# A change to a kernel

A Trainium2 kernel in raw Bass. Each change is traced through the code before it is run; then its result is given, and at the end why.

## The inputs

From the reference program:

~~~python
D_MODEL = 1024
BATCH = 1
SEQ = 1024
DEPTH = 1
SSM_WIDTH = D_MODEL // 2
SSM_GROUP = 16
SSM_GROUPS = SSM_WIDTH // SSM_GROUP
SSM_STATE = 64
SSM_CHUNK_MAX = 512
DT_MIN = 1e-3
DT_MAX = 1e-1
ATTN_HEADS = 8
HEAD_DIM = 64
ATTN_WIDTH = ATTN_HEADS * HEAD_DIM
IDX_HEADS = 8
IDX_DIM = 64
IDX_SCALE = (IDX_HEADS * IDX_DIM) ** -0.5
TOPK_MAX = 256
Q_BLOCK = 128
RMS_EPS = 1e-6
IN_WIDTHS = (
    SSM_WIDTH,
    SSM_WIDTH,
    ATTN_WIDTH,
    HEAD_DIM,
    HEAD_DIM,
    ATTN_WIDTH,
    IDX_HEADS * IDX_DIM,
    IDX_DIM,
    IDX_HEADS,
    D_MODEL,
    D_MODEL,
)
IN_COLS = sum(IN_WIDTHS)
IN_SPLITS = tuple(int(s) for s in np.cumsum(IN_WIDTHS)[:-1])
D_MIX = 2 * D_MODEL
D_ATT = D_MIX // 2
ATT_HEAD_DIM = 64
ATT_HEADS = D_ATT // ATT_HEAD_DIM
ATT_STEPS = 128
DILATIONS = (1, 4, 16)
D_SSM = D_MIX - D_ATT
SSM_HEAD_DIM = 64
SSM_HEADS = D_SSM // SSM_HEAD_DIM
SSM_GROUPS_2 = 2
SSM_STATE_2 = 128
CONV_WIDTH = 4
CHUNK = 128
NORM_EPS = 1e-5
def setup_inputs(seed=0):
    out = dict(first_inputs(seed))
    for name, value in second_inputs(seed + 1).items():
        if name != "x":
            out[name + "_2"] = value
    return out
def setup_inputs(seed=0):
    import zlib
    import numpy as np
    out = dict(_drawn_inputs(seed))
    spreads = {}
    factors = {'norm_g': 8.0,
     'b_mod': 8.0,
     'a_re': 64.0,
     'a_im': 64.0,
     'b_re': 64.0,
     'b_im': 64.0,
     'c_re': 64.0,
     'c_im': 64.0,
     'log_dt': 64.0,
     'b_glu': 50.274,
     'conv_b_2': 3.46,
     'ln_b_2': 2.676}
    for name, (base, spread) in spreads.items():
        noise = np.random.default_rng([zlib.crc32(name.encode()), seed]).standard_normal(out[name].shape)
        drawn = base * np.exp(spread * noise) if base else spread * noise
        out[name] = __import__('jax').numpy.asarray(drawn.astype(out[name].dtype))
    for name, factor in factors.items():
        out[name] = (out[name] * factor).astype(out[name].dtype)
    return out
~~~

## The kernel

This version passes the check below. Parts that the changes do not touch are left out, as marked.

~~~python
from contextlib import ExitStack
import numpy as np
import concourse.bass as bass
from concourse import mybir
F32 = mybir.dt.float32
BF16 = mybir.dt.bfloat16
ALU = mybir.AluOpType
ACT = mybir.ActivationFunctionType
AX_X = mybir.AxisListType.X
P = 128
SEQ = 1024
D = 1024
KD = D // P
NT = SEQ // P
LOADW = 4096
# ... lines 16 to 24 left out
TOPK = 256
IDX_SCALE = 512.0 ** -0.5
ATTN_SCALE = 0.125
RMS_EPS = 1e-6
NORM_EPS = 1e-5
HEADS2 = 16
RES = 4
RUN = P // RES
FAR = 7 * RUN
WINDOW = FAR + 2 * P
CHUNK = 128
CONV_TILES = 12
ALPHA = 2.0 ** 0.25
SLOPES = [2.0 ** (-8.0 * (h + 1) / HEADS2) for h in range(HEADS2)]
BIG = 1.0e30
CAUSAL_FILL = -1.0e37
TAKEN = -3.0e38
TAKEN_LIMIT = -2.0e38
ROUND = 1.5 * 2.0 ** 23
TWO_PI = 2.0 * np.pi
PI2_A = 6.28125
PI2_B = float(np.float32(0.0019350051879882812))
PI2_C = TWO_PI - PI2_A - PI2_B
SIN_SCALE = 6.2831845
HALF_PI = float(np.float32(np.pi / 2))
def prefix(sizes):
    at, out = 0, {}
    for name, n in sizes:
        out[name] = slice(at, at + n)
        at += n
    return out, at
PARAMS, NPARAM = prefix([
    ("c", 8), ("normg", 8), ("bshift", 8), ("bscale", 8),
    ("ar", 16), ("ai", 16), ("ldt", 16), ("br", 256), ("bi", 256), ("cr", 256), ("ci", 256),
    ("dskip", 16), ("bglu", 8),
    ("convw", 48), ("convb", 12), ("dtb", 16), ("alog", 16), ("dskip2", 16), ("attg", 8), ("ssmg", 8)])
EARLY_PARAMS = 32
CONSTS, NCONST = prefix([
    ("ident", 128), ("ones", 128), ("tri", 128), ("step", 256), ("ahead_fill", 128), ("ahead_big", 128)])
def weight_plan():
    loads = ["qi", "q", "xa", "za", "ga0", "ga1", "gb0", "glu",
             "zb", "ao", "gb1", "gate0", "gate1", "bo", "out0", "out1", "xbc0", "xbc1", "xbc2", "zs0", "zs1"]
# ... lines 67 to 72 stand in the diff
EARLY_PAIR = 4
BETWEEN_TURNS = {4 * n + 2 * share: (EARLY_PAIR + n, share) for n in range(4) for share in (FIRST_HALF, SECOND_HALF)}
CHANNELS = (8, 10, 0, 1, 2, 3, 9, 11, 4, 5, 6, 7)
TURNED = [p for p, ch in enumerate(CHANNELS) if ch < 10]
OUT_ORDER = [(f"out{c}", 4 * half + t) for half in range(2) for c in range(2) for t in range(4)]
FIRST_ORDER = [("small", 0), ("small", 2), ("qi", 0), ("qi", 2), ("small", 1), ("small", 3), ("small", 4), ("small", 5),
               ("qi", 1), ("qi", 3)]
SMALL_COLS = 216
NORM_PARTS = ((0, 2), (2, 4), (4, 8))
MOD_ORDER = (0, 2, 1, 3)
MOD_COLS = 128
WARM_PRODUCTS = 10
def unit_plan():
    count = {"small": 6, "glu": 16, "ao": 16, "bo": 16, "gate0": 1, "gate1": 1}
    for j in range(8):
        count[f"pair{j}"] = len(PAIR_UNITS)
    units, first = [], {}
    for name in ["small"] + LOADS:
        first[name] = len(units)
        units += [(name, i) for i in range(count.get(name, 8))]
    units[0:len(FIRST_ORDER)] = FIRST_ORDER
    a = first["out0"]
    units[a:a + 16] = OUT_ORDER
    a = first["xbc0"]
    units[a:a + 4] = [("xbc0", i) for i in (0, 2, 1, 3)]
    a = first["xbc1"]
    first = {name: u + 3 * (u >= a) for name, u in first.items()}
    first["dt"] = a
    units[a:a] = [("dt", i) for i in range(3)]
    a = first["xbc2"]
    first = {name: u + (u >= a) for name, u in first.items()}
    first["sums"] = a
    units[a:a] = [("sums", 0)]
    return units, first
UNITS, FIRST = unit_plan()
WHOLE = {"small", "qi", "q", "gate0", "gate1"}
SPLIT_LOADS = [n for n in LOADS if n not in WHOLE]
LOW, HIGH = 0, 1
PRODUCTS = ((LOW, HIGH), (HIGH, LOW), (HIGH, HIGH))
WIDE_BANKS = 4
SPILLED = ("ga0", "ga1", "gb0", "gb1")
BESIDE = ((2, 2, 4), (4, 1, 4), (4, 1, 4), (4, 1, 4))
# ... lines 115 to 118 left out
def beside(b, place):
    start = FIRST["xa"] + 2 + sum(sum(n) for n in BESIDE[:b]) + sum(BESIDE[b][:place])
    end = FIRST["glu"] if place == 3 else start + BESIDE[b][place]
    return range(start, end)
def unit_bank(u):
    if UNITS[u][0] in ("gb1", "gate0", "gate1"):
        return 0
    if UNITS[u][0] in ("q", "zs0", "zs1"):
        return u % 2
    if UNITS[u][0] == "xa":
        return UNITS[u][1] % WIDE_BANKS
    if UNITS[u][0][:4] == "pair":
        return UNITS[u][1] % 2 if UNITS[u][0] == "pair0" else 0
    return (u + 2) % WIDE_BANKS
def bank_before(u):
    for v in range(u - 1, -1, -1):
        if unit_bank(v) == unit_bank(u):
            return v
    return None
def layer_kernel(nc, x, mods, first_weights, loads, params, consts, rows, alibi, out, x2_dram, gates_dram, q_dram, sums_dram):
    ctx = ExitStack()
    with ctx:
        def sb(name, shape):
            return ctx.enter_context(nc.sbuf_tensor(name, shape, F32))
        def sem(name):
            return ctx.enter_context(nc.semaphore(name))
        W = sb("W", [P, 2, LOADW])
        hT = sb("hT", [P, KD, SEQ])
        arena = sb("arena", [P, 31744])
        pk = sb("pk", [P, NPARAM])
        ck = sb("ck", [P, NCONST])
        small = sb("small", [P, 2816])
        ps = ctx.enter_context(nc.psum_tensor("ps", [P, 8, BANK], F32))
        def area(a, n, pattern=None, **k):
            v = arena[:, a:a + n]
            return v.rearrange(pattern, **k) if pattern else v
        def par(name):
            return pk[:, PARAMS[name]]
        def con(name):
            return ck[:, CONSTS[name]]
        cursor = [0]
        def parts(v):
            b = v.bitcast(BF16)
            names = "abc"[:len(v.shape) - 2]
            lead = " ".join(names)
            return b.rearrange(f"p {lead} (n two) -> p {lead} n two", two=2)
        def low(v):
            b = parts(v)
            return b[:, :, LOW] if len(v.shape) == 2 else b[:, :, :, LOW]
# ... lines 168 to 173 stand in the diff
            v = small[:, cursor[0]:cursor[0] + n]
            cursor[0] += n
            return v.rearrange(pattern, **k) if pattern else v
        ident, tri, ones = con("ident"), con("tri"), con("ones")
        mod_sum = [[area(28672 + 768 * m + 384 * c, 384) for c in range(2)] for m in range(4)]
        csil_wide = area(15872, KD * MOD_COLS, "p (k n) -> p k n", k=KD)
        still = area(16896, 512)
        small_w = area(26944, KD * SMALL_COLS, "p (k n) -> p k n", k=KD)
        square_junk = [area(24064 + 512 * t, 512).bitcast(BF16) for t in range(4)]
        XR0 = area(0, 8192, "p (t d) -> p t d", t=NT)
        h_whole = [area(11776 + 1024 * k, 1024) for k in range(4)] + [area(19968 + 1024 * k, 1024) for k in range(4)]
        SC = area(0, 4608)
        qiT = area(4608, 4096, "p (f t) -> p f t", f=4)
        yaT = qiT
        qT1 = qiT
        gbT = area(0, 8192, "p (f t) -> p f t", f=KD)
        kiT = area(8704, 1024)
        vwT = area(25920, 1024)
        kT1 = area(9728, 1024)
        vw = area(10752, 1024, "p (t c) -> p t c", t=NT)
        U = area(11776, 4096, "p (g c) -> p g c", g=PAIRS)
        mT = area(11776, 8192, "p (f t) -> p f t", f=KD)
        zaT = area(19968, 4096, "p (f t) -> p f t", f=4)
        flags = area(30208, 1024)
        running = area(8704, 1024)
        q_stage = [area(27136 + 512 * s, 512) for s in range(2)]
        stage = [area(8704, 512), area(9216, 512), area(31232, 512)]
        zbT = area(24064, 4096, "p (f t) -> p f t", f=4)
        ybT = zbT
        relu_sl = [area(24064 + 1024 * s, 1024) for s in range(2)]
        tmp = [area(28160 + 512 * s, 512) for s in range(4)]
        XR = area(0, 8192, "p (t d) -> p t d", t=NT)
        gate = area(8704, 1024)
        frow = area(9728, 1024)
        bgate = area(19968, 1024)
        x2_junk = [area(20992 + 1024 * s, 1024) for s in range(2)]
        BH = area(15872, 1024, "p (r g s q) -> p r g s q", r=2, g=BATCH_PAIRS, s=SUB)
        CE = area(16896, 2048, "p (r g s q) -> p r g s q", r=2, g=BATCH_PAIRS, s=8)
        BT = area(18944, 1024, "p (r g m) -> p r g m", r=2, g=BATCH_PAIRS)
        TP = area(24064, 512, "p (g m) -> p g m", g=BATCH_PAIRS)
        cosT = area(24576, 1024)
        sinT = area(25600, 1024)
# ... lines 216 to 279 left out
        s_w = [sem(f"weights_loaded{i}") for i in range(2)]
# ... lines 281 to 343 left out
        s_spill = [sem(f"gate_stored{i}") for i in range(3)]
        s_qst = [sem(f"query_stored{i}") for i in range(2)]
        s_qback = sem("queries_back")
        s_back = [sem(f"{n}_gate_back") for n in ("first", "second")]
        s_ht2 = sem("second_hT_written")
        s_dtv = sem("dt_vector")
        s_dtw = sem("dt_weights_kept")
        s_dta = sem("dt_scalar")
        s_conv = sem("channels_convolved")
        s_silu = sem("channels_activated")
        s_ct = sem("channels_transposed")
        s_xs = sem("channels_placed")
        s_sums = sem("decay_sums_stored")
        s_rows = [sem(f"decay_rows_loaded{i}") for i in range(2)]
        s_cume = sem("decay_sums_copied")
        s_csb = sem("chunk_scores_made")
        s_cbm = sem("chunk_scores_masked")
        s_rel = sem("decay_differences_made")
        s_xg = sem("scaled_inputs_ready")
        s_dec = sem("decays_ready")
        s_mt = sem("masked_products_ready")
        s_yd = sem("chunk_outputs_made")
        s_yo = sem("chunk_outputs_read")
        s_gated = sem("chunks_gated")
        s_nrm = {n: [sem(f"{n}_{w}") for w in names] for n, names in
                 (("ssm", ("squares", "mean", "root", "inverse", "transposed", "placed")),
                  ("att", ("squares", "mean", "root", "inverse")))}
        s_alibi = sem("alibi_loaded")
        s_ln = [sem(f"layernorm_{w}") for w in ("var", "root", "row")]
        s_out = sem("output_stored")
        s_att = [{w: sem(f"att1_{w}") for w in ("scores", "biased", "exp", "inverse", "scaled", "transposed",
                                                "weighted", "read")},
                 {w: sem(f"att2_{w}") for w in ("scores", "biased", "exp", "inverse", "scaled", "transposed", "copied",
                                                "weighted", "read")}]
        s_att[0]["copied"] = [sem(f"att1_copied{x}") for x in range(2)]
        block = ctx.enter_context(nc.Block())
        def unit_end(name):
            return max(u for u, (load, _) in enumerate(UNITS) if load == name) + 1
        def conv_ready(ct):
            i = {0: 2, 1: 3}.get(ct, 2 * (ct % 4) + 1)
            return FIRST[f"xbc{ct // 4}"] + i + 1
        def turns_of(p):
# ... lines 386 to 395 stand in the diff
            q = u - FIRST["ga0"]
            return q % 2, q // 2
        def sc_at(i):
            return SC[:, 64 * i * (i + 1):64 * i * (i + 1) + P * (i + 1)]
        def turned(n):
            return n % KD, n // KD
        def mod_weights(m):
            return W[:, m, :] if m < 2 else hT[:, 4 * m - 8:4 * m - 4, :].rearrange("p k t -> p (k t)")
        items1 = [(i, j, i, j) for i in range(NT) for j in range(HEADS1 // 2)]
        items2 = [(j, i, i, j) for j in range(HEADS2 // 2) for i in range(NT)]
        def pair_gate(j):
            return mixA[:, j, :] if j else y2_sum
        def groups_of(items):
            g, out_ = 0, []
            for it in items:
                blocks, mine = it[2] + 1, []
                for b in range(0, blocks, 4):
                    mine.append((g, b, min(4, blocks - b)))
                    g += 1
                out_.append(mine)
            return out_
        groups1 = groups_of(items1)
        def products(groups, m):
            return groups[m][-1][0] + 1
        def far_keys(i):
            return RUN * i if i >= 2 else 0
        def far_turned(i):
            return RUN * (i - i % 2) if i >= 2 else 0
        def window(i):
            return far_keys(i) + P * min(i + 1, 2)
        def near_place(i, back):
            return (i + 1 + back) % 2
        V_TURNS = {0: (0, "far"), 1: (0, "near")}
        for j in range(1, 8):
            V_TURNS[8 * j - 2], V_TURNS[8 * j - 1] = (j, "far"), (j, "near")
        item_group, v_group, groups_made = {}, {}, []
        count = 0
        for n in range(len(items2) + 2):
            if 1 <= n <= len(items2):
                item_group[n - 1] = count
                count += 1
            if n in V_TURNS:
                v_group[n] = count
                count += 1
            groups_made.append(count)
        FREE_BANK = 6
        def apart(i, b0, x):
            return i >= FREE_BANK and b0 > 0 and x == 0
        def turned_bank(i, b0, x):
            return 0 if apart(i, b0, x) else 6 + x
        @block.sync
        def _(sp):
            def load(n):
                if LOADS[n] in ("gate1", "bo"):
                    sp.wait_ge(s_gsum, 1 if LOADS[n] == "gate1" else 2)
                elif LOADS[n] == "out0":
                    sp.wait_ge(s_unit, unit_end("gb1"))
                elif n >= 2:
# ... lines 454 to 460 stand in the diff
                    sp.wait_ge(s_dec, m - 1)
                row = sums_dram[16 * c + 8 * g:16 * c + 8 * g + 8, :].rearrange("h l -> (h l)").unsqueeze(0).to_broadcast([P, 1024])
                nc.sync.dma_start(sums_rows[m % 2].rearrange("p h l -> p (h l)"), row).then_inc(s_rows[m % 2], 16)
            nc.sync.dma_start(pk[:, 0:EARLY_PARAMS], params[:, 0:EARLY_PARAMS]).then_inc(s_par, 16)
            def tokens(part):
                t0, t1 = NORM_PARTS[part]
                nc.sync.dma_start(XR0[:, t0:t1, :], x[t0 * P:t1 * P].rearrange("(t p) d -> p t d", p=P))\
                    .then_inc(s_x[part], 16)
            tokens(0)
            tokens(1)
            nc.sync.dma_start(ck[:, 0:256], consts[:, 0:256]).then_inc(s_con, 16)
            for m in MOD_ORDER[:2]:
                nc.sync.dma_start(mod_weights(m), mods[m]).then_inc(s_modw[m], 16)
            nc.sync.dma_start(small_w, first_weights.rearrange("p (k n) -> p k n", k=KD)).then_inc(s_smallw, 16)
            for m in MOD_ORDER[2:]:
                nc.sync.dma_start(mod_weights(m), mods[m]).then_inc(s_modw[m], 16)
            tokens(2)
            load(0)
            nc.sync.dma_start(pk[:, EARLY_PARAMS:], params[:, EARLY_PARAMS:]).then_inc(s_par2, 16)
            nc.sync.dma_start(ck[:, 256:], consts[:, 256:]).then_inc(s_con2, 16)
            for n in range(1, len(LOADS)):
                if LOADS[n] not in ("gate1", "bo", "out0"):
                    load(n)
                name = LOADS[n - 1]
                if name == "xbc2":
                    sp.wait_ge(s_cume, 1)
                    nc.sync.dma_start(sums_dram, sumsT).then_inc(s_sums, 16)
                    sp.wait_ge(s_sums, 16)
                    sums_row(0)
                    sums_row(1)
                if name == "zs0":
                    for m in range(2, 7):
                        sums_row(m)
                if name == "zs1":
                    for m in range(7, 16):
                        sums_row(m)
                if name == "q":
                    for i in range(8):
                        sp.wait_ge(s_free, FIRST["q"] + i + 1)
                        at_ = (i // 2) * SEQ + (i % 2) * 512
                        nc.sync.dma_start(q_dram[:, at_:at_ + 512], q_stage[i % 2]).then_inc(s_qst[i % 2], 16)
                if name == "zb":
                    for slot in range(2):
                        sp.wait_ge(s_qst[slot], 16 * 4)
                    nc.sync.dma_start(qT1.rearrange("p f t -> p (f t)"), q_dram).then_inc(s_qback, 16)
                if name in SPILLED:
                    for u in range(FIRST[name], unit_end(name)):
                        slot, _ = spill_slot(u)
                        at_ = (4 * int(name[2]) + UNITS[u][1] // 2) * SEQ + (UNITS[u][1] % 2) * 512
                        sp.wait_ge(s_free, u + 1)
                        nc.sync.dma_start(gates_dram[int(name[1] == "b"), :, at_:at_ + 512], stage[slot])\
                            .then_inc(s_spill[slot], 16)
                        if u == FIRST["gb1"] + 5:
                            load(LOADS.index("gate1"))
                    if name == "gb1":
                        load(LOADS.index("bo"))
                        load(LOADS.index("out0"))
            for t in range(NT):
                sp.wait_ge(s_ln[2], t + 1)
                nc.sync.dma_start(out[t * P:(t + 1) * P, :], res[:, t, :]).then_inc(s_out, 16)
            sp.wait_ge(s_out, 16 * NT)
        @block.gpsimd
        def _(pool):
            chain = [0]
            def link(ins):
                chain[0] += 1
                ins.then_inc(s_g, 1)
                pool.wait_ge(s_g, chain[0])
            def mult(o, a, b):
                return nc.gpsimd.tensor_tensor(o, a, b, ALU.mult)
# ... lines 531 to 540 stand in the diff
            pool.wait_ge(s_prv, 3)
            pool.wait_ge(s_par2, 16)
            pool.wait_ge(s_con2, 16)
            link(nc.gpsimd.memset(CE[:], 0.0))
            def output_blocks(b):
                gs = slice(BATCH_PAIRS * b, BATCH_PAIRS * (b + 1))
                cr = par("cr").rearrange("p (g q) -> p g q", g=PAIRS)[:, gs, :]
                ci = par("ci").rearrange("p (g q) -> p g q", g=PAIRS)[:, gs, :]
                if b:
                    pool.wait_ge(s_yps, b)
                for first, n in ((0, 3), (3, 2)):
                    t1, t2 = (area(31240 + 192 * w, 64 * n, "p (k g q) -> p k g q", k=n, g=BATCH_PAIRS) for w in range(2))
                    shape = [P, n, BATCH_PAIRS, PG]
                    er = pw[:, 0, first:first + n, gs].unsqueeze(3).to_broadcast(shape)
                    ei = pw[:, 1, first:first + n, gs].unsqueeze(3).to_broadcast(shape)
                    cr_, ci_ = (v.unsqueeze(1).to_broadcast(shape) for v in (cr, ci))
                    def place(r, half):
                        rows_, cols = slice(64 * half, 64 * half + 64), slice(PG * half, PG * half + PG)
                        dst = CE[rows_, r, :, 3 + first:3 + first + n, cols].rearrange("p g k q -> p k g q")
                        return nc.gpsimd.tensor_tensor(dst, t1[rows_], t2[rows_], ALU.subtract)
                    mult(t1, cr_, er)
                    link(mult(t2, ci_, ei))
                    for half in range(2):
                        last = place(0, half)
                    link(last)
                    mult(t1, cr_, ei)
                    link(mult(t2, ci_, er))
                    link(nc.gpsimd.tensor_scalar(t1, t1, -1.0, None, ALU.mult))
                    for half in range(2):
                        last = place(1, half)
                        if first:
                            last.then_inc(s_bhg, 1)
                        elif half:
                            link(last)
                pool.wait_ge(s_bhg, 2 * (b + 1))
            def turns(b):
                gs = slice(BATCH_PAIRS * b, BATCH_PAIRS * (b + 1))
                pool.wait_ge(*((s_hout, b) if b else (s_ixa, 6 * HEADS1)))
                turn = cosT.rearrange("p (g c) -> p g c", g=BATCH_PAIRS)
                link(mult(turn, con("step").unsqueeze(1).to_broadcast([P, BATCH_PAIRS, NCH]),
                          frac[:, gs].unsqueeze(2).to_broadcast([P, BATCH_PAIRS, NCH])))
                link(nc.gpsimd.tensor_scalar(sinT, cosT, ROUND, None, ALU.add))
                link(nc.gpsimd.tensor_scalar(sinT, sinT, ROUND, None, ALU.subtract))
                nc.gpsimd.tensor_tensor(sinT, cosT, sinT, ALU.subtract).then_inc(s_turn, 1)
                pool.wait_ge(s_turn, b + 1)
            def gelu_low(b):
                pool.wait_ge(s_ya, b + 1)
                v = yaT[:, b, :]
                nc.gpsimd.tensor_tensor(low(v), v, high(v), ALU.subtract).then_inc(s_yalow, 1)
# ... lines 590 to 608 left out
            for c in range(8):
# ... lines 610 to 615 left out
                nc.gpsimd.tensor_tensor(low(za), za, high(za), ALU.subtract).then_inc(s_comb, 1)
# ... lines 617 to 626 left out
            def gated_low(m):
# ... lines 628 to 630 left out
                nc.gpsimd.tensor_tensor(low(v), v, high(v), ALU.subtract).then_inc(s_yblow, 1)
# ... lines 632 to 639 left out
            for slot, times in enumerate((12, 12, 8)):
# ... lines 641 to 672 left out
            for name in ("xbc1", "xbc2", "zs0", "zs1"):
                split(name)
            split("pair0")
            split("woS0")
            split("woS1")
            split("pair1")
            def pair_done(j):
                if j:
                    pool.wait_ge(s_ysq, j + 1)
                    nc.gpsimd.tensor_tensor(y2_sum, y2_sum, pair_y, ALU.add).then_inc(s_yacc, 1)
                else:
                    pool.wait_ge(s_ysq, 1)
                for half in range(2):
                    pool.wait_ge(s_yg, 2 * j + half + 1)
                    v = mixA[:, j, half * 512:half * 512 + 512]
                    nc.gpsimd.tensor_tensor(low(v), v, high(v), ALU.subtract).then_inc(s_alow, 1)
                if j:
                    pool.wait_ge(s_yacc, j)
                pool.wait_ge(s_alow, 2 * j + 2)
            for j in range(8):
                if j >= 1:
                    pair_done(j - 1)
                if j == 7:
                    pool.wait_ge(s_unit, unit_end("pair7"))
                    pool.wait_ge(s_x2st, 16 * NT)
                    nc.gpsimd.dma_start(hT[:], x2_dram.rearrange("t p d -> p t d")).then_inc(s_xr, 16)
                split(f"pair{j + 2}" if j < 6 else f"woA{j - 6}")
            pair_done(7)
            pool.wait_ge(s_att[1]["weighted"], 32)
            nc.gpsimd.dma_start(lng, rows[2]).then_inc(s_row, 16)
            nc.gpsimd.dma_start(lnb, rows[3]).then_inc(s_row, 16)
            pool.wait_ge(s_xr, 32)
            for t in range(NT):
                nc.gpsimd.tensor_tensor(res[:, t, :], res[:, t, :], hT[:, t, :], ALU.add).then_inc(s_xadd, 1)
                pool.wait_ge(s_xadd, t + 1)
        @block.tensor
        def _(pe):
            mm = nc.tensor.matmul
            def operands(name, i):
                whole = name in WHOLE
                w = W[:, LOADS.index(name) % 2, :] if name in LOADS else None
# ... lines 714 to 719 stand in the diff
                    if whole:
                        return h_whole[k][:, t0:t0 + n]
                    return h_parts(k, t0, n) if tile is hT else parts(tile[:, k, t0:t0 + n])
                half = (i % 2) * 512
                full = slice(0, 512)
                if name == "dt":
                    return KD, [(full, lambda k: parts(dt_weights[:, k, :]), lambda k: acts(hT, k, half, 512))]
                if name[:4] == "gate":
                    return 1, [(full, lambda k: ones, lambda k: gate[:, 512 * int(name[4]):512 * int(name[4]) + 512])]
                if name == "small" and i < 2:
                    return KD, [(full, lambda k: weights(KD, k, P, 72), lambda k: acts(hT, k, half, 512))]
                if name == "small":
                    return KD, [(full, lambda k: weights(KD, k, 0, P), lambda k: acts(hT, k, half, 512))]
                if name == "glu":
                    c0 = (i % 2) * 512 + (i // 4) * P
                    h0 = ((i // 2) % 2) * 512
                    return 4, [(full, lambda k: weights(4, k, c0, P), lambda k: acts(yaT, k, h0, 512))]
                if name == "ao":
                    return 4, [(full, lambda k: weights(4, k, (i // 2) * P, P), lambda k: acts(zaT, k, half, 512))]
                if name == "bo":
                    h0 = (i // 8) * 512
                    return 4, [(full, lambda k: weights(4, k, (i % 8) * P, P), lambda k: acts(ybT, k, h0, 512))]
                if name in ("out0", "out1", "zs0", "zs1"):
                    src = mT if name[0] == "o" else hT
                    return KD, [(full, lambda k: acts(src, k, i * P, P), lambda k: weights(KD, k, 0, 512))]
                if name[:4] == "pair":
                    what, h = PAIR_UNITS[i]
                    c0 = P * "qkvz".index(what)
                    return KD, [(full, lambda k: weights(KD, k, c0, P), lambda k: acts(hT, k, h * 512, 512))]
                if name[:2] == "wo":
                    src = mixS if name[2] == "S" else mixA
                    return KD, [(full, lambda k: acts(src, k, i * P, P), lambda k: weights(KD, k, 0, 512))]
                return KD, [(full, lambda k: weights(KD, k, (i // 2) * P, P), lambda k: acts(hT, k, half, 512))]
            def unit(u, share=None):
                name, i = UNITS[u]
                n = LOADS.index(name) if name in LOADS else None
                whole = name in WHOLE
                if name[:4] == "gate":
                    pe.wait_ge(s_gsum, int(name[4]) + 1)
                elif (name, i) == ("small", 0) and share != 1:
                    pe.wait_ge(s_smallw, 16)
                elif (name, i) == ("dt", 0):
                    pe.wait_ge(s_dtw, 1)
                elif name in LOADS and i == 0 and share != 1:
                    if whole:
                        pe.wait_ge(s_w[n % 2], loads_done(n))
# ... lines 766 to 793 left out
                steps, pieces = operands(name, i)
                some = range(steps)
                if share is not None and len(pieces) == 1:
                    some = some[:steps // 2] if share == 0 else some[steps // 2:]
                elif share is not None:
                    pieces = pieces[:len(pieces) // 2] if share == 0 else pieces[len(pieces) // 2:]
                spans = [(piece, some) for piece in pieces]
                for (cols, lhs, rhs), span in spans:
                    for k in span:
# ... lines 803 to 806 left out
                        if whole:
                            last = mm(o, left, right, start=(k == 0), stop=(k == steps - 1))
                            continue
                        for a, b in PRODUCTS:
                            last = mm(o, left[:, :, a], right[:, :, b], start=(k == 0 and (a, b) == PRODUCTS[0]),
                                      stop=(k == steps - 1 and (a, b) == PRODUCTS[-1]))
# ... lines 813 to 817 left out
            def turn_tiles(src, rows_made, made, read, between):
                for n in range(16):
# ... lines 820 to 827 left out
                    last.then_inc(made, 1)
                    between(n)
            halves = (slice(0, DH), slice(DH, P))
            def pair_attention(sems, items, groups, q_of, k_of, v_of, tiles, filler):
# ... lines 832 to 843 left out
                for n in range(len(items) + 1):
# ... lines 845 to 858 left out
                    if n >= 1:
                        m = n - 1
                        for g, b0, nb in groups[m]:
# ... lines 862 to 874 left out
                            pending.append((m, g, b0, nb))
# ... lines 876 to 1030 left out
            for i in range(2, NT):
                for j in range(HEADS1 // 2):
# ... lines 1033 to 1035 left out
                    for a in range(0, keys, BANK):
                        e = min(a + BANK, keys)
                        for x, rows_ in enumerate((slice(0, 64), slice(64, 128))):
# ... lines 1039 to 1106 left out
            units("gate1")
# ... lines 1108 to 1163 left out
            ahead = FIRST["zs0"]
# ... lines 1165 to 1200 left out
            units("woS0")
            units("woS1")
# ... lines 1203 to 1207 left out
            pe.wait_ge(s_free, unit_end("woS1"))
            window_attention(s_att[1], items2, next_pair)
            pe.wait_ge(s_att[1]["read"], 32)
            wo = FIRST["woA0"]
# ... lines 1212 to 1224 left out
        def _(act):
            A = nc.scalar.activation
            chain = [0]
            def link(ins):
                chain[0] += 1
                ins.then_inc(s_a, 1)
                act.wait_ge(s_a, chain[0])
            def evac(u):
# ... lines 1233 to 1238 left out
                elif name == "small" and i < 4:
                    for tile, rows_ in ((kT1, slice(0, 64)), (kiT, slice(64, 128))):
                        for to in (slice(0, 64), slice(64, 128)):
                            last = A(tile[to, half], bank[rows_], ACT.Copy)
# ... lines 1243 to 1296 left out
                elif name in ("zs0", "zs1"):
# ... lines 1298 to 1312 left out
                elif name[:3] == "woS":
                    if name == "woS0" and i == 0:
# ... lines 1315 to 1396 left out
            for k in range(KD):
                A(h_parts(k, 0, SEQ)[:, :, HIGH], h_whole[k], ACT.Copy).then_inc(s_hhigh, 1)
# ... lines 1399 to 1447 left out
            evacs("gate1")
# ... lines 1449 to 1457 left out
            def x2_high(some):
                for n in some:
                    act.wait_ge(s_xt2, n + 1)
                    k, half = turned(n)
                    A(h_parts(k, half * 512, 512)[:, :, HIGH], ps[:, 4 + n % 4, :], ACT.Copy).then_inc(s_h2, 1)
# ... lines 1463 to 1476 left out
            def steps():
# ... lines 1478 to 1490 left out
            for ct in range(CONV_TILES):
                if ct == 4:
                    steps()
# ... lines 1494 to 1519 left out
            evac(FIRST["zs0"])
# ... lines 1521 to 1523 left out
            evac(FIRST["zs0"] + 1)
            differences(2)
            evac(FIRST["zs0"] + AHEAD)
# ... lines 1527 to 1533 left out
            for m in range(16):
# ... lines 1535 to 1540 left out
                if m + 1 < 16:
                    evac(FIRST["zs0"] + AHEAD + m + 1)
            for u in range(FIRST["zs0"] + AHEAD + 16, FIRST["pair0"] + EARLY_PAIR):
# ... lines 1544 to 1550 left out
            for n in range(16):
                act.wait_ge(s_nrm["ssm"][4], n + 1)
                k, half = turned(n)
                A(high(mixS[:, k, half * 512:half * 512 + 512]), ps[:, 4 + n % 4, :], ACT.Copy,
                  scale=par("ssmg")[:, k:k + 1]).then_inc(s_mixh, 1)
                between_turns(n)
            evacs("woS0")
            evacs("woS1")
# ... lines 1559 to 1574 left out
        def _(dve):
            chain = [0]
            V = nc.vector
            def link(ins):
                chain[0] += 1
                ins.then_inc(s_v, 1)
                dve.wait_ge(s_v, chain[0])
            def mult(o, a, b):
                return V.tensor_tensor(o, a, b, ALU.mult)
            def pair_attention(sems, items, groups, tiles, bias_of, close, between):
# ... lines 1585 to 1595 left out
                for n in range(len(items) + 1):
# ... lines 1597 to 1611 left out
                    if n < len(items):
                        dve.wait_ge(sems["exp"], 2 * n + 2)
                        two = slice((n % 2) * 2, (n % 2) * 2 + 2)
                        V.reciprocal(rden[:, two], den[:, two]).then_inc(sems["inverse"], 1)
# ... lines 1616 to 1619 left out
            def window_attention(sems, items, bias_of, close, extra):
                def copies(m):
                    i, g = items[m][2], item_group[m]
                    for x in range(2):
# ... lines 1624 to 1626 left out
                        to = at2["cols"][:, m % 2, x]
                        far = far_turned(i)
                        if far % P == 0:
                            cols = slice(0 if i else P, 2 * P + far)
                            V.tensor_copy(to[:, cols], ps[:, 6 + x, cols]).then_inc(sems["copied"], 1)
                        else:
                            whole = 2 * P + far - far % P
                            V.tensor_copy(to[:, 0:whole], ps[:, 6 + x, 0:whole])
                            V.tensor_copy(to[0:far % P, whole:whole + P], ps[0:far % P, 6 + x, whole:whole + P])\
# ... lines 1636 to 1646 left out
                for n in range(len(items) + 2):
# ... lines 1648 to 1662 left out
                    if n < len(items):
                        dve.wait_ge(sems["exp"], 2 * n + 2)
                        two = slice((n % 2) * 2, (n % 2) * 2 + 2)
                        V.reciprocal(rden[:, two], den[:, two]).then_inc(sems["inverse"], 1)
# ... lines 1667 to 1697 left out
            def scale_shift(q):
                cols = slice(4 * q, 4 * q + 4)
                dve.wait_ge(s_mcol, 2 * q + 2)
                made = [ps[:, r, :].rearrange("p (c n) -> p c n", n=MOD_COLS)[:, :, 0] for r in range(2)]
                V.tensor_tensor(shf[:, cols], made[0], par("bshift")[:, cols], ALU.add)
                link(V.tensor_tensor(sc1[:, cols], made[1], par("bscale")[:, cols], ALU.add))
# ... lines 1704 to 1721 left out
            V.tensor_tensor(low(dt_weights), dt_weights, high(dt_weights), ALU.subtract).then_inc(s_dtw, 1)
# ... lines 1723 to 1729 left out
            link(V.tensor_scalar(kk, kk, ROUND, None, ALU.subtract))
# ... lines 1731 to 1736 left out
            link(V.tensor_scalar(kk, kk, ROUND, None, ALU.subtract))
            V.tensor_tensor(frac, frac, kk, ALU.subtract)
# ... lines 1739 to 1745 left out
            for k, (a, b) in ((2, (1, 1)), (3, (2, 1)), (4, (2, 2))):
# ... lines 1747 to 1750 left out
                V.tensor_tensor(pw[:, 0, k, :], r1, r2, ALU.subtract)
# ... lines 1752 to 1758 left out
            link(V.tensor_scalar(kk, pw[:, 0, 1, :], 1.0, None, ALU.subtract))
# ... lines 1760 to 1764 left out
            link(V.tensor_tensor(th, th, aid, ALU.subtract))
# ... lines 1766 to 1775 left out
            link(V.tensor_tensor(bb[:, 0], t256[:, 0], t256[:, 1], ALU.subtract))
# ... lines 1777 to 1784 left out
            for k in range(KD):
                dve.wait_ge(s_hhigh, k + 1)
                v = h_parts(k, 0, SEQ)
                V.tensor_tensor(v[:, :, LOW], h_whole[k], v[:, :, HIGH], ALU.subtract).then_inc(s_hlow, 1)
# ... lines 1789 to 1798 left out
            def counts(levels):
                made = []
                for b, i in enumerate(COUNTED):
                    if b >= 2:
                        dve.wait_ge(s_v, made[b - 2])
# ... lines 1804 to 1806 left out
                    made.append(chain[0])
                dve.wait_ge(s_v, chain[0])
            def prepare_counts():
# ... lines 1810 to 1812 left out
                for b, i in enumerate(COUNTED):
# ... lines 1814 to 1817 left out
                for b, i in enumerate(COUNTED):
# ... lines 1819 to 1849 left out
            for b in range(4):
# ... lines 1851 to 1857 left out
                for r in range(2):
                    mult(t1, b_[r], er)
                    link(mult(t2, b_[1 - r], ei))
                    for half in range(2):
                        rows_, cols = slice(64 * half, 64 * half + 64), slice(PG * half, PG * half + PG)
                        last = V.tensor_tensor(BH[rows_, r, :, :, cols], t1[rows_], t2[rows_], ALU.add if r else ALU.subtract)
# ... lines 1864 to 1884 left out
                link(V.tensor_tensor(gi, by_pair(rot_a), by_pair(rot_b), ALU.subtract))
# ... lines 1886 to 1895 left out
                V.tensor_tensor(gr, by_pair(rot_a), by_pair(rot_b), ALU.subtract).then_inc(s_hout, 1)
# ... lines 1897 to 1914 left out
            for b, i in enumerate(COUNTED):
                n = P * (i + 1)
                s_, f_, c_ = sc_at(i), flags[:, 0:n], running[:, 0:n]
                link(V.tensor_scalar(s_, s_, digits4[:, b:b + 1], sign4[:, b:b + 1], ALU.subtract, ALU.mult))
# ... lines 1919 to 1934 left out
            def split_out(name, pieces=(0, 8)):
                n = LOADS.index(name)
                dve.wait_ge(s_w[n % 2], loads_done(n))
                w = W[:, n % 2, 512 * pieces[0]:512 * pieces[1]]
                if pieces[1] == 8:
                    dve.wait_ge(s_pack, SPLIT_LOADS.index(name))
                last = V.tensor_tensor(low(w), w, high(w), ALU.subtract)
                if pieces[1] == 8:
                    last.then_inc(s_pack, 1)
            def gate_sums(item):
# ... lines 1945 to 1949 left out
                n = LOADS.index(f"gate{r}")
                v = gate[:, 512 * r:512 * r + 512]
                w = W[:, half_of(n), :].rearrange("p (k n) -> p k n", k=KD)[:, k, :]
                if k == 0:
                    dve.wait_ge(s_w[half_of(n)], loads_done(n))
# ... lines 1955 to 1962 left out
            for i in range(16):
                dve.wait_ge(s_comb, 25 + i)
                m = mT[:, i % 8, (i // 8) * 512:(i // 8) * 512 + 512]
                V.tensor_tensor(low(m), m, high(m), ALU.subtract).then_inc(s_mlow, 1)
                if 11 <= i < 15:
                    split_out("out1", (2 * i - 22, 2 * i - 20))
            dve.wait_ge(s_free, unit_end("gate1"))
# ... lines 1970 to 1981 left out
            def x2_low(some):
                for n in some:
# ... lines 1984 to 1986 left out
                    V.tensor_tensor(v[:, :, LOW], ps[:, 4 + n % 4, :], v[:, :, HIGH], ALU.subtract).then_inc(s_ht2, 1)
# ... lines 1988 to 1997 left out
            def steps():
# ... lines 1999 to 2013 left out
            for ct in range(CONV_TILES):
                if ct == 4:
                    steps()
                if ct == 8:
                    dve.wait_ge(s_cume, 1)
                    V.tensor_tensor(dte, dte, cst, ALU.subtract).then_inc(s_dtv, 1)
# ... lines 2020 to 2064 left out
            for m in range(16):
# ... lines 2066 to 2091 left out
                dve.wait_ge(s_free, FIRST["zs0"] + m + 1)
# ... lines 2093 to 2108 left out
            for n in range(16):
# ... lines 2110 to 2112 left out
                V.scalar_tensor_tensor(low(v), ps[:, 4 + n % 4, :], par("ssmg")[:, k:k + 1], high(v),
                                       ALU.mult, ALU.subtract).then_inc(s_nrm["ssm"][5], 1)
# ... lines 2115 to 2148 left out
            def row_norm(t):
# ... lines 2150 to 2152 left out
                V.scalar_tensor_tensor(row, row, mean, lng, ALU.subtract, ALU.mult)
# ... lines 2154 to 2156 left out
            for u in range(FIRST["woA0"], len(UNITS)):
# ... lines 2158 to 2165 left out
                if u == FIRST["woA0"]:
# ... lines 2167 to 2169 left out
def arrange(inputs):
# ... lines 2171 to 2177 left out
    at = {}
    pos = 0
    for name, n in (("xa", 512), ("za", 512), ("q", 512), ("k", 64), ("v", 64), ("zb", 512), ("qi", 512), ("ki", 64),
                    ("wi", 8), ("ga", 1024), ("gb", 1024)):
        at[name] = w_in[:, pos:pos + n]
        pos += n
    q2, k2, v2, z2, zs2, xbc2, dt2 = np.split(w_in2, np.cumsum([1024, 1024, 1024, 1024, 1024, 1536]), axis=1)
    made = {
        "small": np.concatenate([at["k"], at["ki"], at["v"], at["wi"], dt2], axis=1),
        "qi": at["qi"], "xa": at["xa"], "za": at["za"], "q": at["q"], "zb": at["zb"],
        "glu": a["w_glu"][0], "ao": a["w_a_o"][0], "bo": a["w_b_o"][0]}
    for n in range(6):
        made[f"mod{n}" if n < 4 else f"gate{n - 4}"] = a["w_mod"][0][:, 512 * n:512 * n + 512]
    for n in range(2):
        cols = slice(512 * n, 512 * n + 512)
        made[f"ga{n}"], made[f"gb{n}"] = at["ga"][:, cols], at["gb"][:, cols]
        made[f"out{n}"], made[f"zs{n}"] = a["w_out"][0][:, cols], zs2[:, cols]
    order = np.concatenate([np.arange(P * ch, P * ch + P) for ch in CHANNELS])
    for n in range(3):
        made[f"xbc{n}"] = xbc2[:, order[512 * n:512 * n + 512]]
    for j in range(8):
        cols = slice(128 * j, 128 * j + 128)
        made[f"pair{j}"] = np.concatenate([q2[:, cols], k2[:, cols], v2[:, cols], z2[:, cols]], axis=1)
    for j in range(2):
        cols = slice(512 * j, 512 * j + 512)
        made[f"woA{j}"], made[f"woS{j}"] = a["w_out_2"][0][:1024, cols], a["w_out_2"][0][1024:, cols]
    loads = np.stack([tiles(made[n]) for n in LOADS])
    mods = np.stack([tiles(made[f"mod{n}"]) for n in range(4)])
    first_weights = made["small"].reshape(KD, P, SMALL_COLS).transpose(1, 0, 2).reshape(P, KD * SMALL_COLS)
# ... lines 2207 to 2238 left out
    for name, v in (("ident", np.eye(P)), ("tri", r[:, None] <= r[None, :]), ("ones", 1.0),
                    ("step", np.arange(NCH)[None, :]), ("ahead_fill", ahead * CAUSAL_FILL), ("ahead_big", ahead * BIG)):
        consts[:, CONSTS[name]] = v
# ... lines 2242 to 2244 left out
    times = sum(((d >= 0) & (d % n == 0) & (d <= 128 * n)).astype(np.float64) for n in (1, 4, 16))
    alibi = np.stack([d, np.where(times > 0, -np.log(np.maximum(times, 1)), BIG)]).astype(np.float32)
    return {"x": a["x"][0], "mods": mods, "first_weights": first_weights, "loads": loads, "params": params, "consts": consts, "rows": rows, "alibi": alibi}
def kernel(**inputs):
# ... lines 2249 to 2254 left out
    for name, v in arrange(inputs).items():
        v = _np.ascontiguousarray(v)
        arrays[f"in_{name}"] = v
        args.append(nc.dram_tensor(f"in_{name}", v.shape, _mybir.dt.float32, kind="ExternalInput").ap())
# ... lines 2259 to 2266 left out
~~~

## The check

Each version is built for the chip and then run in the instruction-level simulator with its race detector on. The run must end, and the outputs must be finite and agree with the reference within bounds. A version can fail by a data race, a semaphore race, a deadlock, NaN or inf, wrong values, a read of memory that it has not written, or a refusal by the build. The simulator fills memory that was never written with NaN and refuses most reads of bytes that still belong to an earlier tile.

## Change 1, to the kernel above

~~~diff
--- before.py
+++ after.py
@@ -67,6 +67,30 @@
     loads += ["pair0", "woS0", "woS1"] + [f"pair{j}" for j in range(1, 8)] + ["woA0", "woA1"]
     return loads
 LOADS = weight_plan()
+PLANAR = ("zs0", "zs1", "woS0", "woS1", "woA0", "woA1")
+SPARE_CHUNK = 16
+def half_of(n):
+    return (n + (LOADS[n] == "gate1")) % 2
+def chunk_plan():
+    slots, hole = [list(range(8)), list(range(8, 16))], SPARE_CHUNK
+    loaded, made = {}, {}
+    for n, name in enumerate(LOADS):
+        h = half_of(n)
+        loaded[name] = made[name] = sorted(slots[h])
+        if name in PLANAR:
+            made[name] = [hole] + loaded[name][:7]
+            hole = loaded[name][7]
+        slots[h] = made[name]
+    return loaded, made
+LOADED_AT, MADE_AT = chunk_plan()
+def chunk_runs(name):
+    at, runs = LOADED_AT[name], []
+    for k in range(8):
+        if k and at[k] == at[k - 1] + 1 and at[k] != SPARE_CHUNK:
+            runs[-1][1] += 1
+        else:
+            runs.append([k, 1])
+    return runs
 PAIR_UNITS = (("q", 0), ("q", 1), ("k", 0), ("k", 1), ("v", 0), ("v", 1), ("z", 0), ("z", 1))
 FIRST_HALF, SECOND_HALF = 0, 1
 AHEAD = 2
@@ -168,6 +192,8 @@
         def high(v):
             b = parts(v)
             return b[:, :, HIGH] if len(v.shape) == 2 else b[:, :, :, HIGH]
+        def planes(v):
+            return v.bitcast(BF16).rearrange("p (two t) -> p t two", two=2)
         def h_parts(k, t0, n):
             return hT[:, k, :].bitcast(BF16).rearrange("p (two t) -> p t two", two=2)[:, t0:t0 + n, :]
         def little(n, pattern=None, **k):
@@ -386,10 +412,12 @@
             return sum(q <= p for q in TURNED)
         def chunk_of(m):
             return m % NT, m // NT
-        def half_of(n):
-            return (n + (LOADS[n] == "gate1")) % 2
         def loads_done(n):
-            return 16 * sum(half_of(m) == half_of(n) for m in range(n + 1))
+            return 16 * sum(len(chunk_runs(LOADS[m])) for m in range(n + 1) if half_of(m) == half_of(n))
+        def chunks(at, n):
+            if at == SPARE_CHUNK:
+                return ck[:, CONSTS["step"].start:CONSTS["step"].start + 512]
+            return W[:].rearrange("p a b -> p (a b)")[:, 512 * at:512 * (at + n)]
         def spill_slot(u):
             if UNITS[u][0] == "gb1":
                 return 2, u - FIRST["gb1"]
@@ -454,7 +482,9 @@
                     sp.wait_ge(s_unit, unit_end(LOADS[n - 2]))
                 else:
                     sp.wait_ge(s_mcol, MOD_ORDER.index(n) + 1)
-                nc.sync.dma_start(W[:, half_of(n), :], loads[n]).then_inc(s_w[half_of(n)], 16)
+                for k, run in chunk_runs(LOADS[n]):
+                    nc.sync.dma_start(chunks(LOADED_AT[LOADS[n]][k], run), loads[n][:, 512 * k:512 * (k + run)])\
+                        .then_inc(s_w[half_of(n)], 16)
             def sums_row(m):
                 c, g = chunk_of(m)
                 if m >= 2:
@@ -531,10 +561,14 @@
             def split(name, pieces=(0, 8)):
                 n = LOADS.index(name)
                 pool.wait_ge(s_w[n % 2], loads_done(n))
-                w = W[:, n % 2, :]
-                for a in range(512 * pieces[0], 512 * pieces[1], 512):
-                    v = w[:, a:a + 512]
-                    last = nc.gpsimd.tensor_tensor(low(v), v, high(v), ALU.subtract)
+                for k in range(*pieces):
+                    v = chunks(LOADED_AT[name][k], 1)
+                    if name in PLANAR:
+                        to = planes(chunks(MADE_AT[name][k], 1))
+                        nc.gpsimd.tensor_copy(to[:, :, HIGH], high(v))
+                        last = nc.gpsimd.tensor_tensor(to[:, :, LOW], v, high(v), ALU.subtract)
+                    else:
+                        last = nc.gpsimd.tensor_tensor(low(v), v, high(v), ALU.subtract)
                 if pieces[1] == 8:
                     last.then_inc(s_pack, 1)
                     pool.wait_ge(s_pack, SPLIT_LOADS.index(name) + 1)
@@ -714,6 +748,11 @@
                 def weights(steps, k, c0, n):
                     if name == "small":
                         return small_w[:, k, c0:c0 + n]
+                    if name in PLANAR:
+                        return planes(chunks(MADE_AT[name][k], 1))
+                    if steps == KD and name in MADE_AT:
+                        v = chunks(MADE_AT[name][k], 1)[:, c0:c0 + n]
+                        return v if whole else parts(v)
                     v = w.rearrange("p (k n) -> p k n", k=steps)[:, k, c0:c0 + n]
                     return v if whole else parts(v)
                 def acts(tile, k, t0, n):
~~~

### Trace

1. The diff, hunk by hunk.
   - Module level: adds `PLANAR`, `SPARE_CHUNK = 16`, `half_of`, `chunk_plan`, `LOADED_AT`/`MADE_AT` and `chunk_runs`. The two halves of `W` become chunks 0..15 of 512 floats, with chunk 16 extra.
   - `planes(v)`: a bf16 view with the low plane first and the high plane second.
   - `loads_done` counts 16 per run; `chunks(at, n)` maps chunk 16 to `ck` columns.
   - `load`: one DMA per run, each adding 16 to `s_w[half_of(n)]`.
   - Pool `split`: works per chunk. For a `PLANAR` name it copies high and writes low into `MADE_AT`.
   - PE `weights`: reads through `MADE_AT`.

2. Indices. `LOADS` starts qi 0, q 1, and continues to gate0 11, gate1 12, bo 13, out0 14, out1 15, xbc0..2 16..18, zs0 19, zs1 20, pair0 21, woS0 22, woS1 23, pair1..pair7 24..30, woA0 31, woA1 32. Before zs0 no name is planar, so `slots` stays 0..7 and 8..15, and every load is one run at its old place. gate1 takes half 1, as in the old local `half_of`.

3. `chunk_plan` by hand.
   - zs0 (half 1): loaded 8..15, made [16, 8..14], hole 15.
   - zs1 (half 0): loaded 0..7, made [15, 0..6], hole 7.
   - pair0: loaded and made [8..14, 16].
   - woS0: loaded [0..6, 15], made [7, 0..6], hole 15.
   - woS1: loaded [8..14, 16], made [15, 8..14], hole 16.
   - pair1: 0..7. pair2: 8..15. These alternate through pair7.
   - woA0: loaded 8..15, made [16, 8..14], hole 15. woA1: loaded 0..7, made [15, 0..6].

   Is chunk order k kept? `LOADED_AT[name][k]` receives DRAM columns `512 * k`, and `MADE_AT[name][k]` receives the split of that same k. Yes.

4. Runs and semaphore values. pair0, woS0 and woS1 each have two runs; the others have one. For pair0, 14 is followed by 16, so `at[k] == at[k - 1] + 1` fails and k=7 starts a run. Could a DMA cross from `W` into chunk 16? No run contains 16 with a neighbour. For pair0, `loads_done(21)` sums half 1: 1, 3, 5, 7, 9, 11, 12, 13, 15, 17, 19 give 11 runs and pair0 gives 2, so 13·16 = 208, which is all that has been issued. Can a partial mix of the two DMAs meet the wait? It needs both full 16s, and the next load in that half waits on `unit_end(LOADS[n - 2])`, so no later increment can fill it. Closed.

5. Is the spare in bounds, and is it alive? `CONSTS`: ident 0, ones 128, tri 256, step 384, ahead_fill 640, ahead_big 768, end 896. `chunks(16)` is 384..895, exactly 512 columns, and it spares `tri`, `ident` and `ones`. The printed reader of step is `turns(b)`, on Pool itself and earlier. The readers of `ahead_fill` and `ahead_big` are left out. Pool's first write there follows `pool.wait_ge(s_w[n % 2], loads_done(n))` for zs0, whose load waits for the xbc1 units, which belong to the second layer. A first-layer causal mask would therefore be over. The printed window attention has its own `alibi` rows with `BIG`. A second-layer reader of these columns cannot be excluded, but no printed line has one.

6. Who wrote the bytes PE reads, and who can overwrite them?
   - zs0 chunk 16: Pool writes it at k=0, and `s_pack` covers it before PE, because `last` is the k=7 instruction. Those PE waits are among the left-out lines, as for every split load.
   - zs1 writes chunk 15, the source of zs0's k=7. Pool waits on `s_pack` after zs0's split, so that read has ended.
   - pair0's DMA overwrites 8..14 and 16 after `unit_end("zs0")`. It leaves 15 alone, which PE still needs for zs1.
   - woS0's DMA overwrites 0..6 and 15 after `unit_end("zs1")`. Its split writes 7, last read by zs1's k=7.
   - woS1's DMA follows pair0's units. Its split writes 15, last read by woS0's split.
   - pair1's DMA takes 0..7 after `unit_end("woS0")`; pair2's takes 8..15 after `unit_end("woS1")`.
   - woA0's split writes 16, unused since woS1's split read it. woA1's split writes 15, read by woA0's split.

   No pair of these lacks an order.

7. Inside one planar split. For k=1 of zs0, v is chunk 9 and `to` is chunk 8. `nc.gpsimd.tensor_copy(to[:, :, HIGH], high(v))` writes bytes 1024..2047 of chunk 8, and the next instruction writes bytes 0..1023. The preceding k=0 `tensor_tensor` reads all of chunk 8 into chunk 16. No wait stands between them. Can the write overtake the read?

   Both are Pool instructions over the same 128 partitions, without a partition shift. The Trainium skill's GPSIMD page says a core starts instruction N+1 once it finishes its share of N, and that the hazard is reading partitions that a different core wrote. Here each core overwrites only bytes that it has itself read. So the chip's order holds for this write-after-read.

   Would the race detector agree? `output_blocks` does use `link(last)` before rewriting `t1`, an order of the same kind, so the author sometimes buys it. That does not show that it is required. The copy of k and the low write of k touch disjoint bytes. No instruction reads what its Pool predecessor wrote: chunk k+1 is still DMA data when it is read. This stays the main doubt, with k = 7 (write 14, read 15) as much as k = 1.

8. In-place overlap. Before, `low(v)` wrote over v's own low halves. The planar form has `to` and `v` in different chunks for every k, so no instruction reads and writes the same bytes.

   Where does `high(v)` come from? It is the upper half of each float as loaded, a truncation to bf16; low = v − high. The same two numbers reach PE as before.

9. Operands. `tensor_copy` has a bf16 source at step 2 and a bf16 destination at step 1, both in SBUF. `tensor_tensor` has fp32 and bf16 inputs and a bf16 output. The 512-column chunks start at multiples of 2048 bytes in `W`, and chunk 16 starts at 1536 bytes in `ck`. All meet element alignment. No PSUM operand is given to Pool.

10. PE side. For zs and wo units, `weights(KD, k, 0, 512)` is the right operand, so `planes(...)` as [P, 512, 2] indexed `right[:, :, b]` gives 512 contiguous bf16. Dropping c0 and n is harmless since they are 0 and 512. For pair0, k=7 reads chunk 16 with `[:, c0:c0 + n]` and `parts`, matching the in-place split of non-planar names. glu, ao and bo have steps 4 and fall to the old line; their data is one run, with the old layout. Whole names qi and q return fp32 v.

11. Other readers of `W`. DVE `split_out` uses `W[:, n % 2, ...]` for out names, which are not planar and load at 0..7 or 8..15. `gate_sums` uses `half_of`, now at module level. Their waits use `loads_done`, whose values for these are unchanged at 16 per load.

12. Deadlock. The added waits are none; the counts rise with the DMAs that feed them. SP issues the second run right after the first without a wait between. Nothing new can block.

13. Weighing. The chunk rotation, counts and views agree on every trip, and each overwrite follows a PE or Pool wait. The riskiest new access is the Pool copy into the chunk that its predecessor reads, closed by Pool's per-core order over identical partitions. Next is the reuse of the constants, closed only as far as printed. The forecast is a pass, with a data race on Pool as the likeliest failure.

Verdict before the run: it passes the check (chance of passing: 66 in 100).

### Result

The version failed with a data race.

~~~text
RaceCondition: Single-core race (core 0)
WRITE(W) without proper synchronization with prior op READ(W) which is Pool instruction #355, but this WRITE is only synchronized with Pool instructions through #353.
Prior Instruction I-966 :  PL TensorTensor out=[dt.bfloat16@ck_set+768:[[1792, 128], [1, 512]]] in=[dt.float32@W_set+4096:[[8192, 128], [1, 512]], dt.bfloat16@W_set+8193:[[16384, 128], [2, 512]]] op=AluOpType.subtract 
Current Instruction I-967 :  PL TensorCopy out=[dt.bfloat16@W_set+8704:[[16384, 128], [1, 512]]] in=[dt.bfloat16@W_set+9217:[[16384, 128], [2, 512]]] 
~~~

## Trying a fix

Step 7 found this pair: in zs0's split, I-967 (k=1 `tensor_copy`) writes chunk 8's high plane at bf16 8704, which I-966 (#355, k=0 subtract) reads from float 4096. Synchronization ends at #353. Every later k needs its predecessor's completion waited for; `link(last)` supplies it in all PLANAR splits.

~~~diff
--- before.py
+++ after.py
@@ -565,4 +565,6 @@
                     v = chunks(LOADED_AT[name][k], 1)
                     if name in PLANAR:
+                        if k > pieces[0]:
+                            link(last)
                         to = planes(chunks(MADE_AT[name][k], 1))
                         nc.gpsimd.tensor_copy(to[:, :, HIGH], high(v))
~~~

Seven links per planar split order each write after both reads of the previous chunk; k=7 keeps only its `s_pack` increment, so no count there moves. `s_g` rises only in Pool order and no printed link follows these splits. Entry to the next split already waits on `s_pack`. The remaining risk is a hidden second-layer reader of `step`, `ahead_fill` or `ahead_big`, or a left-out reader of `W` in the old layout; neither is printed. Chance of passing: 85 in 100.

The patched version passed the check.

The pass confirms that seven waits on `s_g` in each planar split cure the fault for the check, the patched version not having been run on a chip. It does not test `link(last)` at each k apart. The patch keeps the chunk rotation and the planar layout and gives up only the overlap of neighbouring chunks on Pool's cores inside one planar split. The printed code shows no other place to mend.

## Why change 1 failed

The deciding rule comes from the message: issue order on Pool does not count as order for an overwrite. The old loop had no such pair, since each subtract wrote only its own chunk.

The chip is likely unharmed (not run): both instructions start at partition 0, so each core overwrites only rows that it has read, and the Trainium skill's GPSIMD page says a core starts the next instruction once its share of the last is finished.

On a chip. Only the checker objects to this; by the code and the pages no harm to the result on a chip follows (not run).

The trace in hindsight. Step 7 found the exact pair. Its "So the chip's order holds for this write-after-read." agrees with the skill page, but the trace then let that per-core start order stand for the check, and of `link(last)` it said "That does not show that it is required." Nothing supported the assumption that the race detector accepts issue order on Pool.

The printed Pool code does not settle it. In `output_blocks`, `link(last)` stands between `place(0, half)`, which reads `t1`, and `mult(t1, cr_, ei)`, which rewrites it: a write after a read over one buffer, ordered by a semaphore. Step 7's "an order of the same kind" is not right, though: the last `place` starts at partition 64 and the `mult` at partition 0, so different cores hold the same rows and that wait can be needed on the chip, while the pair in `split` has no such shift.

Step 6's "No pair of these lacks an order" is true of the pairs between loads that it listed, and leaves out the pair inside one split. Step 13 closed the doubt that step 7 had left open by the same per-core order, and its "each overwrite follows a PE or Pool wait" is false of the k=1 copy and of every later chunk's copy in a planar split. The recounted chunk places, the 208 and the constants' columns hold.

To carry over. When a change makes a Pool instruction write bytes that an earlier Pool instruction reads, look for a semaphore wait or an explicit drain that orders the write after the read: this check does not take Pool's issue order for it, even when both cover the same partitions.
